# A change to a kernel

A Trainium2 kernel in raw Bass. Each change is traced through the code before it is run; then its result is given, and at the end why.

## The inputs

From the reference program:

~~~python
D_MODEL = 1024
BATCH = 1
SEQ = 512
DEPTH = 1
D_A = 512
HEAD_DIM_A = 128
N_HEADS_A = D_A // HEAD_DIM_A
CHUNK_A = 64
N_HEADS_B = 8
HEAD_DIM_B = 64
D_B = N_HEADS_B * HEAD_DIM_B
IDX_HEADS = 8
IDX_DIM = 64
TOPK_MAX = 256
Q_BLOCK = 128
N_BUCKETS = 32
MAX_DISTANCE = 128
ALPHA = (2 * DEPTH) ** 0.25
BETA = (8 * DEPTH) ** -0.25
LN_EPS = 1e-5
RMS_EPS = 1e-6
SPLITS = [D_A, D_A, D_A, D_A, D_B, D_B, D_B, D_B, IDX_HEADS * IDX_DIM, IDX_DIM, IDX_HEADS, D_MODEL, D_MODEL]
N_IN = sum(SPLITS)
kernel_name = "hgrn2_dsa_gated_hybrid_deepnorm"
_drawn_inputs = setup_inputs
def setup_inputs(seed: int = 0) -> dict:
    key = jax.random.key(seed)
    ks = jax.random.split(key, 12)
    f32 = jnp.float32
    x = jax.random.normal(ks[0], (BATCH, SEQ, D_MODEL), f32)
    w_in = jax.random.normal(ks[1], (DEPTH, D_MODEL, N_IN), f32) * D_MODEL ** -0.5
    b_in = jax.random.normal(ks[2], (DEPTH, N_IN), f32) * 0.02
    w_up_a = jax.random.normal(ks[3], (DEPTH, D_A, D_MODEL), f32) * (D_A ** -0.5) * BETA
    w_up_b = jax.random.normal(ks[4], (DEPTH, D_B, D_MODEL), f32) * (D_B ** -0.5) * BETA
    w_out = jax.random.normal(ks[5], (DEPTH, D_MODEL, D_MODEL), f32) * (D_MODEL ** -0.5) * BETA
    lb_logits = jax.random.normal(ks[6], (DEPTH, D_A), f32) * 0.5
    norm_a_g = 1.0 + 0.02 * jax.random.normal(ks[7], (DEPTH, D_A), f32)
    rel_bias = jax.random.normal(ks[8], (N_BUCKETS, N_HEADS_B), f32) * 0.5
    ln_g = 1.0 + 0.02 * jax.random.normal(ks[9], (DEPTH, D_MODEL), f32)
    ln_b = 0.02 * jax.random.normal(ks[10], (DEPTH, D_MODEL), f32)
    return {"x": x, "w_in": w_in, "b_in": b_in, "w_up_a": w_up_a, "w_up_b": w_up_b, "w_out": w_out,
            "lb_logits": lb_logits, "norm_a_g": norm_a_g, "rel_bias": rel_bias, "ln_g": ln_g, "ln_b": ln_b}
def setup_inputs(seed=0):
    import zlib
    import numpy as np
    out = dict(_drawn_inputs(seed))
    spreads = {}
    factors = {'b_in': 8.0,
     'w_up_b': 2.876,
     'norm_a_g': 8.0,
     'rel_bias': 8.0,
     'ln_g': 2.845,
     'ln_b': 2.92}
    for name, (base, spread) in spreads.items():
        noise = np.random.default_rng([zlib.crc32(name.encode()), seed]).standard_normal(out[name].shape)
        drawn = base * np.exp(spread * noise) if base else spread * noise
        out[name] = __import__('jax').numpy.asarray(drawn.astype(out[name].dtype))
    for name, factor in factors.items():
        out[name] = (out[name] * factor).astype(out[name].dtype)
    return out
~~~

## The kernel

This version passes the check below. Parts that the changes do not touch are left out, as marked.

~~~python
from contextlib import ExitStack
import numpy as np
import concourse.bass as bass
from concourse import mybir
F32 = mybir.dt.float32
F32R = mybir.dt.float32r
I32 = mybir.dt.int32
ALU = mybir.AluOpType
ACT = mybir.ActivationFunctionType
P = 128
D_MODEL, SEQ, DEPTH = 1024, 512, 1
D_A = D_B = 512
HEADS_A, HEADS_B, HEADS_I = 4, 8, 8
TOPK = min(256, SEQ // 4)
BUCKETS, MAX_DISTANCE = 32, 128
ALPHA = (2 * DEPTH) ** 0.25
LN_EPS, RMS_EPS = 1e-5, 1e-6
KT = D_MODEL // P
TB = SEQ // P
UW = 256
QSCALE = 64 ** -0.5
WSCALE = HEADS_I ** -0.5
NEG = -1e30
TAKEN = -3e38
F_FLOOR = -40.0
SEG = 64
NSEG = SEQ // SEG
LEVELS = (64, 32, 16, 8, 4, 2, 1)
UNITS = ["kiwi", "qi0", "qi1", "zb0", "zb1", "za0", "za1", "qb0", "kb0", "vb0", "qb1", "kb1", "vb1",
         "ia0", "ia1", "fa0", "fa1", "qa0", "qa1", "ga0", "ga1", "ga2", "ga3",
         "gb0", "gb1", "up0", "gb2", "up1", "gb3", "up2", "up3"]
NMAIN = len(UNITS)
NOUT = 4
NU = NMAIN + NOUT
COLUMNS = {"qa": 0, "fa": 512, "ia": 1024, "za": 1536, "qb": 2048, "kb": 2560, "vb": 3072, "zb": 3584,
           "qi": 4096, "ki": 4608, "wi": 4672, "ga": 4680, "gb": 5704}
WKI = 64 + HEADS_I
NPROJ = [sum(n != "kiwi" and not n.startswith("up") for n in UNITS[:u]) for u in range(NMAIN + 1)]
DOTS = [(b, h) for b in range(1, TB) for h in range(HEADS_I)]
ITEMS = [(b, 4 * g + h) for g in range(2) for b in range(TB) for h in range(4)]
GROUPS = [(g, b) for g in range(2) for b in range(TB)]
QK0 = len(DOTS)
TREE0 = QK0 + len(ITEMS)
N_CONSTS = 6
T5W = 3 * P
TREE = [("diag", 0), ("diag", 1), ("lv", 0), ("lv", 1), ("128", 0), ("lv", 2),
        ("256", 0), ("lv", 3), ("256", 1), ("lv", 4), ("lv", 5), ("lv", 6)]
NTREE = len(TREE)
Q_DOTS = 4 * 3
Q_ITEM = [39 + 2 * (i // 2) if i < 16 else 55 + 4 * ((i - 16) // 2) // 3 for i in range(len(ITEMS))]
Q_GROUP = [Q_ITEM[4 * n + 3] + 4 for n in range(len(GROUPS))]
Q_PREP = (64, 68)
Q_NEAR = (72, 77)
Q_TREE = (73, 82)
TREE_AT = (0, 0, 1, 1, 2, 2, 3, 3, 4, 4, 5, 6)
Q_MERGE = Q_TREE[1] + 10
LO_DVE = (0, 1) + tuple(range(Q_PREP[0] // 4 + 1, Q_MERGE // 4 + 2))
ROUNDS = TOPK // 8
DMA_SCRATCH, CONST_BYTES, ALIGNED = 4096, 128, 6144
FAR_COPIES = [sum(b >= 2 and h % 4 < 2 for b, h in ITEMS[:i + 1]) for i in range(len(ITEMS))]
def topk_rounds():
    plan = {}
    for b, first, per in ((1, 18, 1.8), (2, 27, 1.8), (3, 36, 1.8)):
        for r in range(ROUNDS):
            plan.setdefault(first + int(r / per), []).append((b, r))
    return plan
def hybrid_kernel(nc, x_t, x_tok, w_units, w_kiwi, b_cols, b_ia, b_vb, lb_cols, g_cols, rel_bias,
                  ln_g, ln_b, one_hot, ident, causal, tree_masks, out):
    with ExitStack() as ctx:
        def sb(name, shape, dt=F32, stack=ctx):
            return stack.enter_context(nc.sbuf_tensor(name, shape, dt))
        def sem(name):
            return ctx.enter_context(nc.semaphore(name))
# ... lines 74 to 99 left out
            cum = sb("cum", [P, HEADS_A, SEQ], stack=s)
# ... lines 101 to 150 left out
        ps = [ctx.enter_context(nc.psum_tensor(f"bank{i}", [P, 512], F32)) for i in range(8)]
# ... lines 152 to 155 left out
        t5_row = nc.dram_tensor("t5_row", [HEADS_B, T5W], F32).ap()
# ... lines 157 to 173 left out
        proj_out = [sem(f"proj_out{j}") for j in range(2)]
        log_full, log_out = sem("log_full"), [sem(f"log_out{j}") for j in range(2)]
        turn_full, turn_out = sem("turn_full"), [sem(f"turn_out{j}") for j in range(2)]
        pv_done, recur_done = sem("pv_done"), sem("recur_done")
        out_out = [sem(f"out_out{j}") for j in range(2)]
        up_out = [sem(f"up_out{j}") for j in range(4)]
        w_idx_done, relu_used, pen_done = sem("w_idx_done"), sem("relu_used"), sem("pen_done")
        logit_pre, exp_done, rcp_done, norm_done = (sem(n) for n in ("logit_pre", "exp_done", "rcp_done", "norm_done"))
        z_sig, gate_a_done = sem("z_sig"), sem("gate_a_done")
        f_dve, f_act, cum_done, k_done = (sem(n) for n in ("forget_dve", "forget_act", "cum_done", "k_done"))
        seg_decay, rl_done, near_done = sem("seg_decay"), sem("rl_done"), sem("near_done")
        reset_set, far_done = sem("reset_set"), sem("far_done")
        dist_end, dist_pool, dist_dve = sem("dist_end"), sem("dist_pool"), sem("dist_dve")
        fac_done, qk_done = sem("fac_done"), sem("qk_done")
        sq_done, rms_done, branch_a = (sem(n) for n in ("sq_done", "rms_done", "branch_a"))
        o_hi_done, o_lo_done = sem("o_hi_done"), sem("o_lo_done")
        mix_done, m_hi_done, m_lo_done = (sem(n) for n in ("mix_done", "m_hi_done", "m_lo_done"))
        y_full, y_aggr = sem("y_full"), sem("y_aggr")
        ln_log, ln_rstd, y_done = sem("ln_log"), sem("ln_rstd"), sem("y_done")
        rounds = topk_rounds()
        def unit_width(u):
            return WKI if u < NMAIN and UNITS[u] == "kiwi" else UW
        def raw(u):
            return kiwi_raw if u == 0 else w_raw[:, u % 2, :].rearrange("p (k n) -> p k n", k=KT)
        def split_target(u, kiwi, over_x, ring):
            if u == 0:
                return kiwi
            if NMAIN <= u < NMAIN + 2:
                c = (u - NMAIN) * UW
                return over_x[:, :, c:c + UW]
            return ring[:, u % 2, :, :]
        def wait_split_target(eng, u):
            gb3, up2, up3 = (UNITS.index(n) for n in ("gb3", "up2", "up3"))
            last = {NMAIN: gb3, NMAIN + 1: gb3, NMAIN + 2: up2, NMAIN + 3: up3}.get(u, u - 2)
            if last >= 1:
                eng.wait_ge(part_done, parts(last, 1))
        def parts(u, i):
            return 2 * u + i if u else 1
        def wait_lo(eng, u, n):
            if u in LO_DVE:
                eng.wait_ge(lo_dve, 4 * LO_DVE.index(u) + n)
            else:
                eng.wait_ge(lo_done, 4 * (u - sum(d < u for d in LO_DVE)) + n)
        def wait_proj_out(eng, name, i):
            eng.wait_ge(proj_out[i], NPROJ[UNITS.index(name)] + 1)
        def wait_log_out(eng, idx):
            eng.wait_ge(log_out[idx % 2], idx // 2 + 1)
        def wait_turn_out(eng, idx):
            eng.wait_ge(turn_out[idx % 2], idx // 2 + 1)
        def wait_tree_out(eng, p):
            wait_log_out(eng, TREE0 + NTREE * (p + 1) - 2)
            wait_log_out(eng, TREE0 + NTREE * (p + 1) - 1)
        def wait_lvl_multiplied(eng, p, lv):
            eng.wait_ge(log_full, TREE0 + NTREE * p + TREE.index(("lv", lv)) + 1)
        def items_at(q):
            return [i for i in range(len(ITEMS)) if Q_ITEM[i] == q]
        def groups_at(q):
            return [n for n in range(len(GROUPS)) if Q_GROUP[n] == q]
        def rows(h):
            return slice(64 * (h % 2), 64 * (h % 2) + 64)
        def queries(b):
            return slice(b * P, b * P + P)
        def tree_at(q):
            return [(p, n) for p in range(2) for n in range(NTREE) if Q_TREE[p] + TREE_AT[n] == q]
        def flat(ap):
            return ap.rearrange("p a t -> p (a t)")
        def groups(tile, h):
            return tile.rearrange("p (n w) -> p n w", w=2 * h)
        def strided(base, dims):
            return bass.AP(base.tensor, base.offset, [list(base.ap[0])] + dims)
        def forget_tiles(p):
            return (dec_1, log_1) if p else (dec, k_c)
        def att_blocks(a, h=None):
            step = SEQ + P
            if h is None:
                return strided(att[:, a, 0, 0:P], [[step, TB], [1, P]])
            return strided(att[:, a, 0, h:P], [[step, TB], [2 * h, 64 // h], [1, h]])
        def z_part(n):
            return (z_b if n < 4 else z_a)[:, n % 4, :]
        def wait_dist(eng, p, lv):
            if lv % 2:
                eng.wait_ge(dist_dve, 3 * p + lv // 2 + 1)
            else:
                eng.wait_ge(dist_pool, 3 * p + lv // 2)
        def part_out_at(q):
            u, i = (q // 4 - 1, 1) if q % 4 == 0 else (q // 4, 0)
            if u < 0 or q % 2 or not UNITS[u][2:].isdigit():
                return None
            return UNITS[u][:2], 2 * int(UNITS[u][2]) + i
        def merged_at(q):
            part = part_out_at(q)
            return part[1] if part and part[0] == "up" else None
        def level_distance(engine, p, lv):
            h = LEVELS[lv]
            c = groups(flat(cum[:, 2 * p:2 * p + 2, :]), h)
            return engine.tensor_tensor(groups(dec[:, lv % 2, :], h), c,
                                        c[:, :, h - 1:h].broadcast_to([P, 2 * SEQ // (2 * h), 2 * h]), ALU.subtract)
# ... lines 271 to 273 left out
            def load_half(u, a):
                c = slice(a * KT // 2 * UW, (a + 1) * KT // 2 * UW)
                sp.dma_start(w_raw[:, u % 2, c], w_units[u - 1][:, c]).then_inc(w_in[u % 2][a], 16)
# ... lines 277 to 307 left out
        def _(pe):
            def split_product(dst, a_hi, a_lo, b_hi, b_lo, first, last):
                nc.tensor.matmul(dst, a_hi, b_hi, start=first, stop=False)
                nc.tensor.matmul(dst, a_hi, b_lo, start=False, stop=False)
                return nc.tensor.matmul(dst, a_lo, b_hi, start=False, stop=last)
            def wait_piece(u, k):
                if k % 2 == 0:
                    wait_lo(pe, u, k // 2 + 1)
                if u == 0:
                    pe.wait_ge(x_lo_done, k + 1)
            def wait_bank(u, i):
                if NPROJ[u]:
                    pe.wait_ge(proj_out[i], NPROJ[u])
# ... lines 321 to 332 left out
                def kiwi(k):
                    wait_piece(0, k)
                    return split_product(kiwi_bank[0:WKI, :], kiwi_hi[:, k, :], kiwi_lo[:, k, :],
                                         x_hi[:, k, :], x_lo[:, k, :], k == 0, k == KT - 1)
                def first_qi(i, k):
                    wait_piece(1, k)
                    c = slice(i * P, i * P + P)
                    return split_product(proj_bank[i][:], w_hi[:, 1, k, c], w_lo[:, 1, k, c],
                                         x_hi[:, k, :], x_lo[:, k, :], k == 0, k == KT - 1)
# ... lines 342 to 368 left out
            def turn_wi():
                pe.wait_ge(wi_done, 1)
                pe.wait_ge(early_in, 32)
                for t in range(TB):
                    mm = nc.tensor.transpose(turn_bank[0][:, t * HEADS_I:(t + 1) * HEADS_I], wi_t[:, queries(t)],
                                             id_sb[64:WKI, 64:WKI])
                mm.then_inc(wi_turned, 1)
# ... lines 376 to 393 left out
            def log_slot(idx):
                if idx >= 2:
                    wait_log_out(pe, idx - 2)
                return log_bank[idx % 2]
# ... lines 398 to 409 left out
            def scores(i):
                b, h = ITEMS[i]
                dst = log_slot(QK0 + i)
                if b == 0 and h % 2 == 0:
                    wait_proj_out(pe, f"qb{h // 4}", h // 2 % 2)
                    wait_proj_out(pe, f"kb{h // 4}", h // 2 % 2)
                n = (b + 1) * P
                nc.tensor.matmul(dst[:, 0:n], q_b[rows(h), h // 2, queries(b)], k_b[rows(h), h // 2, 0:n],
                                 start=True, stop=True).then_inc(log_full, 1)
            def turn_probs(i):
                b, h = ITEMS[i]
                pe.wait_ge(norm_done, i + 1)
                if i >= 2:
                    wait_turn_out(pe, i - 2)
                for c in range(b + 1):
                    mm = nc.tensor.transpose(turn_bank[i % 2][:, queries(c)], prob[:, i % 4, queries(c)], id_sb[:])
                mm.then_inc(turn_full, 1)
# ... lines 427 to 444 left out
            def tree(p, n):
# ... lines 446 to 454 left out
                elif kind == "lv":
                    if m == 0:
                        pe.wait_ge(near_done, 2 * p + 2)
                    else:
                        pe.wait_ge(qk_done, 2 * (6 * p + m))
                    for a in range(2):
                        for t in range(TB):
# ... lines 462 to 474 left out
                elif kind == "128":
                    pe.wait_ge(far_done, 6 * p + 4)
                    for a in range(2):
                        for t in range(2):
                            mm = nc.tensor.matmul(dst[:, queries(2 * a + t)], far[:, 0, a, queries(t)],
                                                  far[:, 1, a, queries(t)], start=True, stop=True)
                else:
                    pe.wait_ge(far_done, 6 * p + 6)
                    for t in range(2):
                        mm = nc.tensor.matmul(dst[:, t * 256:t * 256 + 256], far[:, 2, m, queries(t)],
# ... lines 485 to 497 left out
            def mean_square(h):
                i = len(ITEMS) + h
                pe.wait_ge(sq_done, h + 1)
                wait_turn_out(pe, i - 2)
                nc.tensor.matmul(turn_bank[i % 2][:], ones_sb[:], square[:, h % 2, :], start=True,
                                 stop=True).then_inc(turn_full, 1)
            def side(q):
                if q == 8:
                    turn_wi()
                for i in range(2 * (q - Q_DOTS), 2 * (q - Q_DOTS) + 2):
                    if 0 <= i < len(DOTS):
                        dots(i)
                for i in items_at(q - 3)[::2]:
                    attend(i)
                for i in items_at(q - 2):
                    turn_probs(i)
                for i in items_at(q):
                    scores(i)
                for p, n in tree_at(q):
                    tree(p, n)
                for h in range(HEADS_A):
                    if q == Q_TREE[h // 2] + 8:
                        recur(h)
                    if q == Q_TREE[h // 2] + 9:
                        mean_square(h)
            def t5_table():
                pe.wait_ge(table_in, 32)
                pe.wait_ge(w_idx_done, 1)
                nc.tensor.matmul(turn_bank[0][0:HEADS_B, 0:T5W], rel_sb[:], hot_sb[:], start=True,
                                 stop=True).then_inc(table_full, 1)
# ... lines 528 to 562 left out
        def _(act):
            def round_tiles(u, k):
                nc.scalar.activation(split_target(u, kiwi_hi, x_hi, w_hi)[:, k, :], raw(u)[:, k, :],
                                     ACT.Copy).then_inc(hi_done, 1)
            def split_hi(u, a):
                if u == 0:
                    act.wait_ge(kiwi_in, 16)
                else:
                    act.wait_ge(w_in[u % 2][a], 16 * (u // 2 + u % 2))
                if a == 0:
                    wait_split_target(act, u)
                round_tiles(u, slice(4 * a, 4 * a + 4))
            def round_x(k):
                act.wait_ge(x_in[k], 16)
                nc.scalar.activation(x_hi[:, k, :], x_raw[:, k, :], ACT.Copy).then_inc(x_hi_done, 1)
# ... lines 578 to 624 left out
            def relu(i):
                b, h = DOTS[i]
                act.wait_ge(log_full, i + 1)
                if i >= 2:
                    act.wait_ge(relu_used, i - 1)
                n = (b + 1) * P
                nc.scalar.activation(relus[:, i % 2, 0:n], log_bank[i % 2][:, 0:n], ACT.Relu,
                                     scale=QSCALE).then_inc(log_out[i % 2], 1)
            def softmax_exp(i):
                b, h = ITEMS[i]
                wait_log_out(act, QK0 + i)
                if i >= 4:
                    act.wait_ge(rcp_done, i // 2 - 1)
                n = (b + 1) * P
                nc.scalar.activation(prob[:, i % 4, 0:n], prob[:, i % 4, 0:n], ACT.Exp,
                                     bias=nmax[:, i % 4:i % 4 + 1], scale=-1.0,
                                     accum_out=prob_sum[:, i % 4:i % 4 + 1]).then_inc(exp_done, 1)
            def normalise(i):
                act.wait_ge(rcp_done, i // 2 + 1)
                n = (ITEMS[i][0] + 1) * P
                nc.scalar.activation(prob[:, i % 4, 0:n], prob[:, i % 4, 0:n], ACT.Copy,
                                     scale=prob_rcp[:, i % 4:i % 4 + 1]).then_inc(norm_done, 1)
            def forget(p, n):
                d, log_sig = forget_tiles(p)
                act.wait_ge(f_dve, 4 * p + (1, 1, 2, 2, 4)[n])
                if n in (1, 3):
                    act.wait_ge(f_act, 5 * p + (1, 0, 3)[n - 1])
                if n == 0:
                    if p == 0:
                        act.wait_ge(lb_step, 4)
                        nc.scalar.activation(lb[:, 6, :], lb[:, 5, :], ACT.Ln, bias=1.0, scale=-1.0).then_inc(lb_log, 1)
                    nc.scalar.activation(d[:, 0, :], d[:, 0, :], ACT.Exp).then_inc(f_act, 1)
                elif n == 1:
                    nc.scalar.activation(d[:, 0, :], d[:, 0, :], ACT.Ln, bias=1.0).then_inc(f_act, 1)
                elif n == 2:
                    nc.scalar.activation(d[:, 1, :], d[:, 1, :], ACT.Exp, scale=-1.0).then_inc(f_act, 1)
                elif n == 3:
                    act.wait_ge(lb_log, 1)
                    for a in range(2):
                        c = slice(a * SEQ, a * SEQ + SEQ)
                        nc.scalar.activation(d[:, 1, c], d[:, 1, c], ACT.Ln, bias=1.0,
                                             scale=lb[:, 5, 2 * p + a:2 * p + a + 1]).then_inc(f_act, 1)
                else:
                    for a in range(2):
                        nc.scalar.activation(k_a[:, 2 * p + a, :], log_sig[:, 1, a * SEQ:a * SEQ + SEQ], ACT.Exp,
                                             bias=lb[:, 6, 2 * p + a:2 * p + a + 1]).then_inc(k_done, 1)
            def near_factors(p):
                act.wait_ge(cum_done, 2 * (p + 1))
                cp = cum[:, 2 * p:2 * p + 2, :]
                if p:
                    wait_lvl_multiplied(act, 0, 0)
                    act.wait_ge(far_done, 6)
                else:
                    act.wait_ge(reset_set, 1)
                nc.scalar.activation(far_g[:], cp[:, :, SEG - 1::SEG], ACT.Exp).then_inc(seg_decay, 1)
                ends = cp[:, :, SEG - 1::SEG]
                for dst, src in ((far_f[:, 0, :, 0:4:2], ends[:, :, 1:8:4]), (far_f[:, 1, :, 1:4:2], ends[:, :, 2:8:4]),
                                 (far_f[:, 2, :, 2:3], ends[:, :, 3:4]), (far_f[:, 3, :, 1:2], ends[:, :, 4:5])):
                    nc.scalar.activation(dst, src, ACT.Exp).then_inc(seg_decay, 1)
                nc.scalar.activation(q_r[:], cp, ACT.Exp).then_inc(rl_done, 1)
                act.wait_ge(dist_end, p + 1)
                nc.scalar.activation(k_l[:], k_l[:], ACT.Exp).then_inc(rl_done, 1)
            def level_factors(p, lv):
                wait_dist(act, p, lv)
                h = LEVELS[lv]
                v = groups(dec[:, lv % 2, :], h)
                nc.scalar.activation(v[:, :, h:2 * h], v[:, :, h:2 * h], ACT.Exp).then_inc(fac_done, 1)
                nc.scalar.activation(v[:, :, 0:h], v[:, :, 0:h], ACT.Exp, scale=-1.0).then_inc(fac_done, 1)
            def tree_copy(p, n):
                kind, m = TREE[n]
                if kind == "diag" or (kind == "lv" and m >= 2):
                    return
                idx = TREE0 + NTREE * p + n
                act.wait_ge(log_full, idx + 1)
                bank = log_bank[idx % 2]
                if kind == "lv":
                    for d in range(2):
                        wait_log_out(act, TREE0 + NTREE * p + d)
                    h = LEVELS[m]
                    for row, col in ((0, 0),) if m == 0 else ((0, 0), (64, 32)):
                        keys = slice(row, row + h)
                        src = bank[keys, :].rearrange("p (a t n) -> p a t n", a=2, t=TB)[:, :, :, col:col + h]
                        base = att[keys, 0, 0, row + h:row + 2 * h]
                        ins = nc.scalar.activation(strided(base, [[TB * SEQ, 2], [SEQ + P, TB], [1, h]]), src, ACT.Copy)
                elif kind == "128":
                    for a in range(2):
                        ins = nc.scalar.activation(
                            strided(att[:, a, 0, P:2 * P], [[2 * (SEQ + P), 2], [1, P]]),
                            bank[:, 2 * a * P:2 * a * P + 2 * P].rearrange("p (t n) -> p t n", t=2), ACT.Copy)
                else:
                    ins = nc.scalar.activation(att[:, m, 0:2, 2 * P:SEQ],
                                               bank[:].rearrange("p (t n) -> p t n", t=2), ACT.Copy)
                ins.then_inc(log_out[idx % 2], 1)
            def squares(h):
                act.wait_ge(recur_done, h + 1)
                if h >= 2:
                    act.wait_ge(branch_a, h - 1)
                nc.scalar.activation(square[:, h % 2, :], out_bank[h % 2][:], ACT.Square).then_inc(sq_done, 1)
            def inverse_rms(h):
                i = len(ITEMS) + h
                act.wait_ge(turn_full, i + 1)
                nc.scalar.activation(square[:, h % 2, :], turn_bank[i % 2][:], ACT.Ln,
                                     bias=eps[:, 0:1]).then_inc(turn_out[i % 2], 1)
                wait_turn_out(act, i)
                nc.scalar.activation(square[:, h % 2, :], square[:, h % 2, :], ACT.Exp,
                                     scale=-0.5).then_inc(rms_done, 1)
            def round_merged(m):
                act.wait_ge(mix_done, m + 1)
                nc.scalar.activation(m_hi[:, m, :], mix[:, m % 2, :], ACT.Copy).then_inc(m_hi_done, 1)
            def side(q):
                for i in range(2 * (q - Q_DOTS), 2 * (q - Q_DOTS) + 2):
                    if 0 <= i < len(DOTS):
                        relu(i)
                for i in items_at(q):
                    softmax_exp(i)
                for i in items_at(q):
                    normalise(i)
                for p in range(2):
                    at = q - Q_PREP[p]
                    if at == 0:
                        forget(p, 0)
                        forget(p, 1)
                    if at == 1:
                        forget(p, 2)
                        forget(p, 3)
                    if at == 2:
                        forget(p, 4)
                    if q == Q_NEAR[p] - 1:
                        near_factors(p)
                for p in range(2):
                    for lv in {0: (1,), 1: (2, 3), 2: (4,), 3: (5,), 4: (6,)}.get(q - Q_TREE[p], ()):
                        level_factors(p, lv)
                for p, n in tree_at(q):
                    tree_copy(p, n)
                for h in range(HEADS_A):
                    if q == Q_TREE[h // 2] + 8:
                        squares(h)
                    if q == Q_TREE[h // 2] + 9:
                        inverse_rms(h)
            nc.scalar.preload_act_table_set("sigmoid_and_others")
            act.dma_start(kiwi_raw[:].rearrange("p k n -> p (k n)"), w_kiwi).then_inc(kiwi_in, 16)
            act.dma_start(bias[:], b_cols).then_inc(early_in, 16)
            act.dma_start(id_sb[:], ident).then_inc(early_in, 16)
# ... lines 768 to 832 left out
        def _(dve):
            steps = [0]
            def link(ins):
                steps[0] += 1
                ins.then_inc(dve_step, 1)
                dve.wait_ge(dve_step, steps[0])
            def split_x(k):
                dve.wait_ge(x_hi_done, k + 1)
                nc.vector.tensor_tensor(x_lo[:, k, :], x_raw[:, k, :], x_hi[:, k, :].bitcast(F32),
                                        ALU.subtract).then_inc(x_lo_done, 1)
            def lower_bound():
                nc.vector.tensor_tensor(lb[:, 1, :], lb[:, 0, :], lb[:, 0, :], ALU.subtract).then_inc(lb_step, 1)
                dve.wait_ge(lb_exp, 1)
                nc.vector.reciprocal(lb[:, 3, :], lb[:, 2, :]).then_inc(lb_step, 1)
                dve.wait_ge(lb_step, 2)
                nc.vector.tensor_tensor(lb[:, 4, :], lb[:, 2, :], lb[:, 3, :], ALU.mult).then_inc(lb_step, 1)
                dve.wait_ge(lb_step, 3)
                nc.vector.tensor_tensor(lb[:, 5, :], lb[:, 4, :], lb[:, 4, :], ALU.subtract).then_inc(lb_step, 1)
                dve.wait_ge(lb_step, 4)
            def turn_t5(h):
                dve.wait_ge(t5_in, 16)
                src = t5_turned[:, h:h + 4, 2 * P - 1:2 * P]
                nc.vector.tensor_copy(t5[:, h:h + 4, :], strided(src, [[2 * P, 4], [-1, 2 * P]])).then_inc(t5_done, 1)
            def leave_bank(u, i):
                name = UNITS[u]
                kind = name[:2]
                if name == "kiwi" and i == 0:
                    dve.wait_ge(k_hi_done, 1)
                    dve.wait_ge(wi_done, 1)
                    nc.vector.scalar_tensor_tensor(out=k_lo2[0:64, :], in0=kiwi_bank[0:64, :],
                                                   scalar=bias[0:64, 2 * u:2 * u + 1], in1=k_hi2[0:64, :].bitcast(F32),
                                                   op0=ALU.add, op1=ALU.subtract).then_inc(kiwi_out, 1)
                    dve.wait_ge(kiwi_out, 1)
                    nc.vector.tensor_copy(k_lo2[64:P, :], k_lo2[0:64, :]).then_inc(k_twice, 1)
# ... lines 867 to 891 left out
            def scale_w():
                dve.wait_ge(wi_turned, 1)
                nc.vector.tensor_scalar(
                    w_idx[:], turn_bank[0][:, 0:TB * HEADS_I].rearrange("p (t h) -> p t h", t=TB),
                    WSCALE, None, ALU.mult).then_inc(w_idx_done, 1)
# ... lines 897 to 915 left out
            def topk_round(b, r):
                link(nc.vector.max(best8[:], score[b][:]))
                link(nc.vector.match_replace(score[b][:], best8[:], score[b][:], TAKEN))
                if r == ROUNDS - 1:
                    nc.vector.tensor_scalar(pen[b][:], score[b][:], TAKEN, NEG, ALU.not_equal,
                                            ALU.mult).then_inc(pen_done, 1)
            def move_probs(i):
                b, h = ITEMS[i]
                dve.wait_ge(turn_full, i + 1)
                if i >= 4:
                    dve.wait_ge(pv_done, i - 3)
                n = (b + 1) * P
                nc.vector.tensor_copy(prob_t[:, i % 4, 0:n], turn_bank[i % 2][:, 0:n]).then_inc(turn_out[i % 2], 1)
# ... lines 929 to 941 left out
            def invert_sums(i):
                dve.wait_ge(exp_done, i + 2)
                if i >= 4:
                    dve.wait_ge(norm_done, i - 2)
                pair = slice(i % 4, i % 4 + 2)
                nc.vector.reciprocal(prob_rcp[:, pair], prob_sum[:, pair]).then_inc(rcp_done, 1)
            def gate_group(n):
                g, b = GROUPS[n]
                dve.wait_ge(pv_done, 4 * n + 4)
                if n == 0:
                    for name in ("zb0", "zb1"):
                        wait_proj_out(dve, name, 0)
                        wait_proj_out(dve, name, 1)
                z = z_b[:, 2 * g:2 * g + 2, queries(b)]
                nc.vector.tensor_tensor(z, out_bank[n % 2][:, 0:2 * P].rearrange("p (c t) -> p c t", c=2), z,
                                        ALU.mult).then_inc(out_out[n % 2], 1)
            def forget(p, n):
                f = flat(cum[:, 2 * p:2 * p + 2, :])
                d, logs = forget_tiles(p)
                log_sig = logs[:, 0, :]
                if n == 0:
                    if p:
                        dve.wait_ge(pv_done, len(ITEMS))
                    wait_proj_out(dve, f"fa{p}", 0)
                    wait_proj_out(dve, f"fa{p}", 1)
                    nc.vector.scalar_tensor_tensor(out=d[:, 0, :], in0=f, scalar=-1.0, in1=f, op0=ALU.mult,
                                                   op1=ALU.min).then_inc(f_dve, 1)
                    nc.vector.tensor_scalar(d[:, 1, :], f, F_FLOOR, None, ALU.max).then_inc(f_dve, 1)
                elif n == 1:
                    dve.wait_ge(f_act, 5 * p + 2)
                    nc.vector.scalar_tensor_tensor(out=log_sig, in0=f, scalar=0.0, in1=d[:, 0, :], op0=ALU.min,
                                                   op1=ALU.subtract).then_inc(f_dve, 1)
                    dve.wait_ge(f_dve, 4 * p + 3)
                    nc.vector.tensor_tensor(logs[:, 1, :], log_sig, f, ALU.subtract).then_inc(f_dve, 1)
                else:
                    dve.wait_ge(f_dve, 4 * p + 4)
                    dve.wait_ge(f_act, 5 * p + 5)
                    link(nc.vector.tensor_tensor(log_sig, log_sig, d[:, 1, :], ALU.add))
                    dve.wait_ge(reset_set, 3)
                    for a in range(2):
                        nc.vector.tensor_tensor_scan(cum[:, 2 * p + a, :], reset[:], log_sig[:, a * SEQ:a * SEQ + SEQ],
                                                     0.0, ALU.mult, ALU.add).then_inc(cum_done, 1)
            def near_products(p):
                dve.wait_ge(rl_done, 2 * p + 2)
                dve.wait_ge(k_done, 2 * (p + 1))
                wait_proj_out(dve, f"qa{p}", 0)
                wait_proj_out(dve, f"qa{p}", 1)
                nc.vector.tensor_tensor(q_r[:], q_r[:], q_a[:, 2 * p:2 * p + 2, :], ALU.mult).then_inc(near_done, 1)
                nc.vector.tensor_tensor(k_l[:], k_l[:], k_a[:, 2 * p:2 * p + 2, :], ALU.mult).then_inc(near_done, 1)
            def far_factors(p):
                dve.wait_ge(seg_decay, 5 * (p + 1))
                for dst, x, y in ((far_f[:, 2, :, 1:2], far_f[:, 2, :, 2:3], far_g[:, :, 2:3]),
                                  (far_f[:, 3, :, 2:3], far_f[:, 3, :, 1:2], far_g[:, :, 5:6]),
                                  (far_f[:, 2, :, 0:1], far_f[:, 2, :, 1:2], far_g[:, :, 1:2]),
                                  (far_f[:, 3, :, 3:4], far_f[:, 3, :, 2:3], far_g[:, :, 6:7])):
                    link(nc.vector.tensor_tensor(dst, x, y, ALU.mult))
            def far_products_128(p):
                dve.wait_ge(near_done, 2 * p + 2)
                if p:
                    dve.wait_ge(log_full, TREE0 + NTREE)
                for kind, (src, quad0) in enumerate(((k_l, 0), (q_r, 2))):
                    for a in range(2):
                        s4 = src[:, a, :].rearrange("p (b s t) -> p b s t", b=2, t=SEG)[:, :, quad0:quad0 + 2, :]
                        f4 = far_f[:, kind, a, :].rearrange("p (b s) -> p b s", b=2)
                        nc.vector.tensor_tensor(far[:, kind, a, :].rearrange("p (b s t) -> p b s t", b=2, t=SEG), s4,
                                                f4.unsqueeze(3).broadcast_to([P, 2, 2, SEG]),
                                                ALU.mult).then_inc(far_done, 1)
            def far_products_256(p):
                for kind, (src, half) in enumerate(((k_l, 0), (q_r, 256)), 2):
                    s4 = src[:, :, half:half + 256].rearrange("p a (s t) -> p a s t", t=SEG)
                    nc.vector.tensor_tensor(far[:, kind, :, :].rearrange("p a (s t) -> p a s t", t=SEG), s4,
                                            far_f[:, kind, :, :].unsqueeze(3).broadcast_to([P, 2, 4, SEG]),
                                            ALU.mult).then_inc(far_done, 1)
            def distance(p, lv):
                if lv > 1:
                    dve.wait_ge(qk_done, 2 * (6 * p + lv - 2))
                level_distance(nc.vector, p, lv).then_inc(dist_dve, 1)
            def level_products(p, lv):
                h = LEVELS[lv]
                ring = (lv - 1) % 2
                dve.wait_ge(fac_done, 2 * (6 * p + lv))
                if lv > 2:
                    wait_lvl_multiplied(dve, p, lv - 2)
                elif p:
                    wait_lvl_multiplied(dve, 0, lv + 4)
                v = groups(dec[:, lv % 2, :], h)
                q = groups(flat(q_a[:, 2 * p:2 * p + 2, :]), h)
                k = groups(flat(k_a[:, 2 * p:2 * p + 2, :]), h)
                nc.vector.tensor_tensor(flat(q_c[:, ring]).rearrange("p (n t) -> p n t", t=h), v[:, :, h:2 * h],
                                        q[:, :, h:2 * h], ALU.mult).then_inc(qk_done, 1)
                nc.vector.tensor_tensor(groups(k_c[:, ring, :], h)[:, :, 0:h], v[:, :, 0:h], k[:, :, 0:h],
                                        ALU.mult).then_inc(qk_done, 1)
            def tree_place(p, n):
                kind, m = TREE[n]
                if kind in ("128", "256") or (kind == "lv" and m < 2):
                    return
                idx = TREE0 + NTREE * p + n
                bank = log_bank[idx % 2]
                dve.wait_ge(log_full, idx + 1)
                if kind == "diag":
                    if p:
                        dve.wait_ge(recur_done, m + 1)
                    else:
                        dve.wait_ge(k_done, 4)
                    nc.vector.tensor_tensor(att_blocks(m), bank[:].rearrange("p (t n) -> p t n", t=TB),
                                            id_sb[:].unsqueeze(1).broadcast_to([P, TB, P]),
                                            ALU.mult).then_inc(log_out[idx % 2], 1)
                    return
                h = LEVELS[m]
                link_level(p, m)
                for a in range(2):
                    src = strided(bank[:, a * 256:a * 256 + 256], [[64, TB], [h, 64 // h], [1, h]])
                    mask = strided(masks_sb[:, m - 2, :], [[0, TB], [h, 64 // h], [1, h]])
                    ins = nc.vector.copy_predicated(att_blocks(a, h), mask, src)
                ins.then_inc(log_out[idx % 2], 1)
            def link_level(p, lv):
                wait_log_out(dve, TREE0 + NTREE * p + TREE.index(("lv", lv - 1)))
            def gate_branch_a(h):
                dve.wait_ge(rms_done, h + 1)
# ... lines 1061 to 1068 left out
            def split_lo(u, j):
                dve.wait_ge(hi_done, 2 * u + j // 2 + 1)
                k = slice(2 * j, 2 * j + 2)
                nc.vector.tensor_tensor(split_target(u, kiwi_lo, x_lo, w_lo)[:, k, :], raw(u)[:, k, :],
                                        split_target(u, kiwi_hi, x_hi, w_hi)[:, k, :].bitcast(F32),
                                        ALU.subtract).then_inc(lo_dve, 1)
            def split_branches(j):
                z = z_a if j < 2 else z_b
                dve.wait_ge(branch_a, HEADS_A)
                dve.wait_ge(o_hi_done, j + 1)
                nc.vector.tensor_tensor(flat(o_lo[:, 2 * j:2 * j + 2, :]), flat(z[:, 2 * j % 4:2 * j % 4 + 2, :]),
                                        flat(o_hi[:, 2 * j:2 * j + 2, :]).bitcast(F32),
                                        ALU.subtract).then_inc(o_lo_done, 1)
            def merge(m):
                u = UNITS.index(f"up{m // 2}")
# ... lines 1084 to 1097 left out
                nc.vector.tensor_tensor(m_lo[:, m, :], mx, m_hi[:, m, :].bitcast(F32),
                                        ALU.subtract).then_inc(m_lo_done, 1)
            def residual(t, half):
                c = slice(half * 512, half * 512 + 512)
                dve.wait_ge(y_full, TB * half + t + 1)
                dve.wait_ge(res_in[t], 16)
                link(nc.vector.scalar_tensor_tensor(out=y_sb[:, t, c], in0=x_res[:, t, c], scalar=ALPHA,
                                                    in1=y_bank[half][t][:], op0=ALU.mult, op1=ALU.add))
                link(nc.vector.bn_stats(stats[:, t, half, :], y_sb[:, t, c]))
            def side(q):
# ... lines 1108 to 1121 left out
                for i in items_at(q):
                    logits(i)
                for b, r in rounds.get(q, ()):
                    topk_round(b, r)
                for i in items_at(q)[::2]:
                    invert_sums(i)
                if u and u + 1 in LO_DVE:
                    for piece in ((), (0,), (1, 2), (3,))[j]:
                        split_lo(u + 1, piece)
                for p in range(2):
                    if q in (Q_PREP[p], Q_PREP[p] + 1, Q_PREP[p] + 2):
                        forget(p, q - Q_PREP[p])
                    if q == Q_NEAR[p]:
                        near_products(p)
                    if q == Q_NEAR[p] + 1:
                        far_factors(p)
                for p in range(2):
                    at = q - Q_TREE[p]
                    if at == -1:
                        distance(p, 1)
                    if at == 1:
                        level_products(p, 2)
                        far_products_128(p)
                    if at == 2:
                        level_products(p, 3)
                        distance(p, 5)
                    if at == 3:
                        level_products(p, 4)
                    if at == 4:
                        level_products(p, 5)
                    if at == 5:
                        level_products(p, 6)
                for p, n in tree_at(q):
                    tree_place(p, n)
                for p in range(2):
                    at = q - Q_TREE[p]
                    if at == 0:
                        level_products(p, 1)
                        distance(p, 3)
                    if at == 2:
                        far_products_256(p)
                for h in range(HEADS_A):
                    if q == Q_TREE[h // 2] + 9:
                        gate_branch_a(h)
                if Q_MERGE <= q < Q_MERGE + 4:
                    split_branches(q - Q_MERGE)
                m = merged_at(q)
                if m is not None:
                    merge(m)
            split_lo(0, 0)
            split_x(0)
            split_lo(0, 1)
            split_x(1)
# ... lines 1175 to 1215 left out
        def _(pool):
            nc.gpsimd.memset(ones_sb[:], 1.0 / P)
            nc.gpsimd.memset(eps[:, 0:1], RMS_EPS)
            nc.gpsimd.memset(eps[:, 1:2], LN_EPS).then_inc(pool_set, 1)
            def split_lo(u, j):
                pool.wait_ge(hi_done, 2 * u + j // 2 + 1)
                k = slice(2 * j, 2 * j + 2)
                nc.gpsimd.tensor_tensor(split_target(u, kiwi_lo, x_lo, w_lo)[:, k, :], raw(u)[:, k, :],
                                        split_target(u, kiwi_hi, x_hi, w_hi)[:, k, :].bitcast(F32),
                                        ALU.subtract).then_inc(lo_done, 1)
            def bias_and_penalty(i):
                b, h = ITEMS[i]
                if i == 0:
                    pool.wait_ge(consts_in, 16 * N_CONSTS)
                if h % 4 == 0:
                    pool.wait_ge(t5_done, h // 4 + 1)
                if h == 0 and b:
                    pool.wait_ge(pen_done, b)
                if i >= 2:
                    wait_log_out(pool, QK0 + i - 2)
                n = (b + 1) * P
                if b >= 2 and h % 4 < 2:
                    nc.gpsimd.tensor_copy(logit[:, i % 2, 0:n - 2 * P], pen[b][:, 0:n - 2 * P]).then_inc(logit_far, 1)
                band = min(n, 2 * P)
                nc.gpsimd.tensor_tensor(logit[:, i % 2, n - band:n], t5[:, h, 2 * P - band:],
                                        pen[b][:, n - band:] if b else causal_sb[:], ALU.add).then_inc(logit_pre, 1)
            def make_reset():
                pool.wait_ge(pen_done, TB - 1)
                nc.gpsimd.memset(far_f[:], 1.0).then_inc(reset_set, 1)
                nc.gpsimd.memset(reset[:], 1.0).then_inc(reset_set, 1)
                pool.wait_ge(reset_set, 2)
                nc.gpsimd.memset(reset[:, 0:SEQ:SEG], 0.0).then_inc(reset_set, 1)
            def end_distance(p):
                pool.wait_ge(cum_done, 2 * (p + 1))
                if p:
                    pool.wait_ge(far_done, 6)
                    wait_lvl_multiplied(pool, 0, 0)
                c = flat(cum[:, 2 * p:2 * p + 2, :]).rearrange("p (s t) -> p s t", t=SEG)
                nc.gpsimd.tensor_tensor(flat(k_l[:]).rearrange("p (s t) -> p s t", t=SEG),
                                        c[:, :, SEG - 1:SEG].broadcast_to([P, 2 * NSEG, SEG]), c,
                                        ALU.subtract).then_inc(dist_end, 1)
            def distance(p, lv):
                if lv == 2 and p == 0:
                    pool.wait_ge(cum_done, 2)
                elif lv == 2:
                    pool.wait_ge(qk_done, 12)
                else:
                    pool.wait_ge(qk_done, 2 * (6 * p + lv - 2))
                level_distance(nc.gpsimd, p, lv).then_inc(dist_pool, 1)
            def side(q):
                j = q % 4
                u = q // 4 + 1
                if u >= 2 and u not in LO_DVE:
                    for piece in ((0,), (1, 2), (3,), ())[j]:
                        split_lo(u, piece)
                if q == Q_ITEM[0] - 1:
                    bias_and_penalty(0)
                    bias_and_penalty(1)
                for i in items_at(q):
                    if i + 2 < len(ITEMS):
                        bias_and_penalty(i + 2)
                if q == Q_PREP[0] - 1:
                    make_reset()
                for p in range(2):
                    if q == Q_NEAR[p] - 1:
                        end_distance(p)
                    at = q - Q_TREE[p]
                    if at == -1:
                        distance(p, 2)
                    if at == 1:
                        distance(p, 4)
                    if at == 3:
                        distance(p, 6)
            for q in range(4 * NMAIN):
                side(q)
            for u in range(NMAIN + 1, NU):
                for j in range(4):
                    split_lo(u, j)
def t5_one_hot():
    d = np.arange(T5W) - (P - 1)
    exact = BUCKETS // 2
    large = exact + (np.log(np.maximum(d, 1).astype(np.float32) / np.float32(exact))
                     / np.float32(np.log(MAX_DISTANCE / exact)) * (BUCKETS - exact)).astype(np.int32)
    bucket = np.where(d < exact, np.maximum(d, 0), np.minimum(large, BUCKETS - 1))
    hot = np.zeros((BUCKETS, T5W), np.float32)
    hot[bucket, np.arange(T5W)] += 1.0
    hot[BUCKETS - 1] -= 1.0
    return hot
def tree_level_masks():
    key, n = np.arange(P)[:, None], np.arange(64)[None, :]
    return np.stack([(key // (2 * h) == n // h) & (key % (2 * h) < h) for h in LEVELS[2:]], 1).astype(np.int32)
def kernel(**inputs):
# ... lines 1308 to 1311 left out
    def unit(rows_by_tile):
        return rows_by_tile.reshape(KT, P, -1).transpose(1, 0, 2).reshape(P, -1)
# ... lines 1314 to 1341 left out
    args = [nc.dram_tensor(f"in_{k}", v.shape, mybir.dt.from_np(v.dtype), kind="ExternalInput").ap()
            for k, v in arrays.items()]
    out = nc.dram_tensor("out_0", (TB, P, D_MODEL), F32, kind="ExternalOutput").ap()
# ... lines 1345 to 1348 left out
~~~

## The check

Each version is built for the chip and then run in the instruction-level simulator with its race detector on. The run must end, and the outputs must be finite and agree with the reference within bounds. A version can fail by a data race, a semaphore race, a deadlock, NaN or inf, wrong values, a read of memory that it has not written, or a refusal by the build. The simulator fills memory that was never written with NaN and refuses most reads of bytes that still belong to an earlier tile.

## Change 1, to the kernel above

~~~diff
--- before.py
+++ after.py
@@ -43,16 +43,16 @@
 TREE0 = QK0 + len(ITEMS)
 N_CONSTS = 6
 T5W = 3 * P
-TREE = [("diag", 0), ("diag", 1), ("lv", 0), ("lv", 1), ("128", 0), ("lv", 2),
-        ("256", 0), ("lv", 3), ("256", 1), ("lv", 4), ("lv", 5), ("lv", 6)]
+TREE = [("diag", 0), ("diag", 1), ("lv", 0), ("lv", 1), ("lv", 2), ("128", 0),
+        ("lv", 3), ("256", 0), ("lv", 4), ("256", 1), ("lv", 5), ("lv", 6)]
 NTREE = len(TREE)
 Q_DOTS = 4 * 3
 Q_ITEM = [39 + 2 * (i // 2) if i < 16 else 55 + 4 * ((i - 16) // 2) // 3 for i in range(len(ITEMS))]
 Q_GROUP = [Q_ITEM[4 * n + 3] + 4 for n in range(len(GROUPS))]
 Q_PREP = (64, 68)
-Q_NEAR = (72, 77)
+Q_NEAR = (72, 78)
 Q_TREE = (73, 82)
-TREE_AT = (0, 0, 1, 1, 2, 2, 3, 3, 4, 4, 5, 6)
+TREE_AT = (0, 0, 1, 1, 2, 3, 3, 4, 4, 5, 5, 6)
 Q_MERGE = Q_TREE[1] + 10
 LO_DVE = (0, 1) + tuple(range(Q_PREP[0] // 4 + 1, Q_MERGE // 4 + 2))
 ROUNDS = TOPK // 8
@@ -183,7 +183,7 @@
         f_dve, f_act, cum_done, k_done = (sem(n) for n in ("forget_dve", "forget_act", "cum_done", "k_done"))
         seg_decay, rl_done, near_done = sem("seg_decay"), sem("rl_done"), sem("near_done")
         reset_set, far_done = sem("reset_set"), sem("far_done")
-        dist_end, dist_pool, dist_dve = sem("dist_end"), sem("dist_pool"), sem("dist_dve")
+        dist_end, dist_done = sem("dist_end"), sem("dist_done")
         fac_done, qk_done = sem("fac_done"), sem("qk_done")
         sq_done, rms_done, branch_a = (sem(n) for n in ("sq_done", "rms_done", "branch_a"))
         o_hi_done, o_lo_done = sem("o_hi_done"), sem("o_lo_done")
@@ -251,10 +251,7 @@
         def z_part(n):
             return (z_b if n < 4 else z_a)[:, n % 4, :]
         def wait_dist(eng, p, lv):
-            if lv % 2:
-                eng.wait_ge(dist_dve, 3 * p + lv // 2 + 1)
-            else:
-                eng.wait_ge(dist_pool, 3 * p + lv // 2)
+            eng.wait_ge(dist_done, 6 * p + lv)
         def part_out_at(q):
             u, i = (q // 4 - 1, 1) if q % 4 == 0 else (q // 4, 0)
             if u < 0 or q % 2 or not UNITS[u][2:].isdigit():
@@ -752,7 +749,7 @@
                     if q == Q_NEAR[p] - 1:
                         near_factors(p)
                 for p in range(2):
-                    for lv in {0: (1,), 1: (2, 3), 2: (4,), 3: (5,), 4: (6,)}.get(q - Q_TREE[p], ()):
+                    for lv in range(max(1, q - Q_TREE[p] + 2), min(6, q - Q_TREE[p] + 2) + 1):
                         level_factors(p, lv)
                 for p, n in tree_at(q):
                     tree_copy(p, n)
@@ -1012,10 +1009,19 @@
                     nc.vector.tensor_tensor(far[:, kind, :, :].rearrange("p a (s t) -> p a s t", t=SEG), s4,
                                             far_f[:, kind, :, :].unsqueeze(3).broadcast_to([P, 2, 4, SEG]),
                                             ALU.mult).then_inc(far_done, 1)
+            def end_distance(p):
+                if p:
+                    dve.wait_ge(far_done, 6)
+                    wait_lvl_multiplied(dve, 0, 0)
+                c = flat(cum[:, 2 * p:2 * p + 2, :]).rearrange("p (s t) -> p s t", t=SEG)
+                dve.wait_ge(cum_done, 2 * (p + 1))
+                nc.vector.tensor_tensor(flat(k_l[:]).rearrange("p (s t) -> p s t", t=SEG),
+                                        c[:, :, SEG - 1:SEG].broadcast_to([P, 2 * NSEG, SEG]), c,
+                                        ALU.subtract).then_inc(dist_end, 1)
             def distance(p, lv):
-                if lv > 1:
+                if lv > 2:
                     dve.wait_ge(qk_done, 2 * (6 * p + lv - 2))
-                level_distance(nc.vector, p, lv).then_inc(dist_dve, 1)
+                level_distance(nc.vector, p, lv).then_inc(dist_done, 1)
             def level_products(p, lv):
                 h = LEVELS[lv]
                 ring = (lv - 1) % 2
@@ -1131,6 +1137,8 @@
                 for p in range(2):
                     if q in (Q_PREP[p], Q_PREP[p] + 1, Q_PREP[p] + 2):
                         forget(p, q - Q_PREP[p])
+                    if q == Q_NEAR[p] - 1:
+                        end_distance(p)
                     if q == Q_NEAR[p]:
                         near_products(p)
                     if q == Q_NEAR[p] + 1:
@@ -1139,18 +1147,11 @@
                     at = q - Q_TREE[p]
                     if at == -1:
                         distance(p, 1)
-                    if at == 1:
-                        level_products(p, 2)
-                        far_products_128(p)
-                    if at == 2:
-                        level_products(p, 3)
-                        distance(p, 5)
-                    if at == 3:
-                        level_products(p, 4)
-                    if at == 4:
-                        level_products(p, 5)
-                    if at == 5:
-                        level_products(p, 6)
+                        distance(p, 2)
+                    if 1 <= at <= 5:
+                        level_products(p, at + 1)
+                    if 1 <= at <= 3:
+                        distance(p, at + 3)
                 for p, n in tree_at(q):
                     tree_place(p, n)
                 for p in range(2):
@@ -1159,6 +1160,8 @@
                         level_products(p, 1)
                         distance(p, 3)
                     if at == 2:
+                        far_products_128(p)
+                    if at == 3:
                         far_products_256(p)
                 for h in range(HEADS_A):
                     if q == Q_TREE[h // 2] + 9:
@@ -1245,23 +1248,6 @@
                 nc.gpsimd.memset(reset[:], 1.0).then_inc(reset_set, 1)
                 pool.wait_ge(reset_set, 2)
                 nc.gpsimd.memset(reset[:, 0:SEQ:SEG], 0.0).then_inc(reset_set, 1)
-            def end_distance(p):
-                pool.wait_ge(cum_done, 2 * (p + 1))
-                if p:
-                    pool.wait_ge(far_done, 6)
-                    wait_lvl_multiplied(pool, 0, 0)
-                c = flat(cum[:, 2 * p:2 * p + 2, :]).rearrange("p (s t) -> p s t", t=SEG)
-                nc.gpsimd.tensor_tensor(flat(k_l[:]).rearrange("p (s t) -> p s t", t=SEG),
-                                        c[:, :, SEG - 1:SEG].broadcast_to([P, 2 * NSEG, SEG]), c,
-                                        ALU.subtract).then_inc(dist_end, 1)
-            def distance(p, lv):
-                if lv == 2 and p == 0:
-                    pool.wait_ge(cum_done, 2)
-                elif lv == 2:
-                    pool.wait_ge(qk_done, 12)
-                else:
-                    pool.wait_ge(qk_done, 2 * (6 * p + lv - 2))
-                level_distance(nc.gpsimd, p, lv).then_inc(dist_pool, 1)
             def side(q):
                 j = q % 4
                 u = q // 4 + 1
@@ -1276,16 +1262,6 @@
                         bias_and_penalty(i + 2)
                 if q == Q_PREP[0] - 1:
                     make_reset()
-                for p in range(2):
-                    if q == Q_NEAR[p] - 1:
-                        end_distance(p)
-                    at = q - Q_TREE[p]
-                    if at == -1:
-                        distance(p, 2)
-                    if at == 1:
-                        distance(p, 4)
-                    if at == 3:
-                        distance(p, 6)
             for q in range(4 * NMAIN):
                 side(q)
             for u in range(NMAIN + 1, NU):
~~~

### Trace

1. The diff, hunk by hunk.
 - `TREE`, `TREE_AT`: "128"/"256" swap places with lv2, lv3 and lv4, so `log_bank` parities change. `Q_NEAR` becomes (72, 78).
 - `dist_pool`, `dist_dve` become one `dist_done`; `wait_dist` waits for `6 * p + lv`.
 - ACT `side`: one `level_factors` per q, from a range.
 - DVE gains `end_distance` (`cum`, `k_l`, `dist_end`); `distance` waits only for `lv > 2`.
 - DVE `side`: `end_distance` at `Q_NEAR[p] - 1`, distances 1 and 2 at -1, 4 to 6 at 1 to 3; `far_products_128` at 2, `far_products_256` at 3.
 - Pool loses `end_distance`, `distance` and their calls.

2. Distance ring, p=0. `Q_TREE[0]` is 73. DVE issues distances 1, 2 at q=72, 3 at 73, 4 at 74, 5 at 75, 6 at 76. One engine makes all increments of `dist_done`, and each level adds one, so value lv means levels 1..lv. For p=1, six are already counted, so `6 * p + lv` fits. Does the ACT range give the right levels? At q=71 it is range(1, 1), empty; q=72 gives lv1, 73 lv2, 74 lv3, 75 lv4, 76 lv5, 77 lv6; q=78 gives range(7, 7), empty. Each level is asked for once.

3. Who orders writes into `dec[:, lv % 2, :]`? Distances 1 and 2 have no wait of their own. For p=0, forget used `dec`; DVE waited `f_act` 5 and linked the add reading `d[:, 1, :]`, and `f_dve` 4 covers the earlier readers. `cum` is covered by `dve.wait_ge(cum_done, 2 * (p + 1))` in `end_distance` at q=71. The Trainium skill's Vector engine page warns that its DRAIN does not make a same-engine read-after-write safe; that wait supplies the needed semaphore. Distances 3..6 follow `qk_done` 2, 4, 6, 8, which mark the products that read the same half.

4. Do distances (1,1) and (1,2) at q=81 overwrite live data? The last readers are `level_products(0, 5)` and `(0, 6)` at q=77 and 78. The removed Pool code waited `qk_done` 12 here. DVE at q=79 places ("lv", 6), waiting for a `log_full` that PE raises only after `qk_done` 12. Both halves are free through that chain.

5. Factors and products. `level_products(0, 1)` at q=73 needs `fac_done` 2, from ACT at q=72, which needs `dist_done` 1, from DVE at q=72. Middle: product 3 at q=75 needs `fac_done` 6 from ACT at 74, needing distance 3 from DVE at 73. Last: product 6 at q=78 needs `fac_done` 12 from ACT at 77, needing distance 6 from DVE at 76. Every link points backwards.

6. Ring of `q_c`, `k_c`. Product 3 waits lv1's `log_full` (n=3, PE q=74); product 4 lv2 (n=4, PE 75); 5 lv3 (n=6, PE 76); 6 lv4 (n=8, PE 77). For p=1, products 1 and 2 wait lv5 and lv6 of p=0. The helper uses `TREE.index`, so the swap is followed. `k_c` served as forget's logs; ACT's reads end at `k_done` 2, waited in `near_products(0)` at q=72.

7. Tree slots. `TREE0` is 24+32=56, so slot parity is n's parity. Bank 0 holds diag0, lv0, lv2, lv3, lv4, lv5; bank 1 holds diag1, lv1, 128, 256, 256, lv6. `log_slot` waits idx-2. By hand: n=5 at q=76 needs n=3 out (ACT 74) and `far_done` 4 (DVE end of 75); n=7 at 77 needs n=5 out (ACT 76) and `far_done` 6 (DVE end of 76); n=9 at 78 needs n=7 out (ACT 77); n=11 at 79 needs n=9 out (ACT 78). The alternating owners of one `log_out` counter are therefore serialised through PE, so a count is met by only one release.

8. `att` order. lv2 is now n=4: DVE waits lv1's release (n=3), while its `log_full` follows PE's wait for lv0's release (n=2). Both ACT writers precede it. The "128" blocks start at `P:2 * P` and "256" at `2 * P:SEQ`, off the diagonal blocks that DVE writes. For p=1, ACT's lv0 copy waits both diag releases, and those wait `recur_done`. `wait_tree_out` on n=10 and n=11 still covers n=9: lv6's product needs n=9's release first. The bodies of `tree` and `recur` are left out, `tree`'s partly and `recur`'s wholly.

9. `k_l` moved to DVE. First write at q=71, then ACT's Exp after `dist_end` 1, then `near_products(0)` after `rl_done` 2. For p=1, does DVE wait for its own later work? `end_distance(1)` runs at q=77 and needs `far_done` 6, raised by `far_products_256(0)` at the end of q=76: four increments at 75, two at 76. With the old 77 in `Q_NEAR` the call would fall at q=76, ahead of it; 78 closes this. PE's read of `k_l` is closed by lv0's `log_full` at q=74.

10. `q_r`, `far_f`, `far_g` for p=1: ACT `near_factors(1)` at q=77 waits `far_done` 6 and lv0, covering all p=0 readers. `near_products(1)` follows at 78, `far_factors(1)` at 79. `far_products_128(1)` at q=84 waits `log_full` 68, so PE is done with `far`; the 256 form at 85 inherits that.

11. A new same-q dependence: ACT at q=77 waits for DVE's `end_distance(1)`, which follows `split_lo(20, 0)`, which needs `hi_done` 41 from ACT. q=81 repeats it with `split_lo(21, 0)` before distance (1,1). The placing of ACT's `split_hi` is among the omitted lines, so this cannot be closed from print; if ACT issues that half before its side work at that q, there is no cycle. At q=71 piece 3 stands in the same position. No printed line shows a cycle.

12. Legality and Pool. The new DVE `tensor_tensor` takes two SBUF fp32 inputs, both from `cum` at the same start partition, so the Vector page's different-quadrant hang does not apply. Pool keeps `make_reset`; its removed waits guarded only the removed writes. Its `far_f` memset is guarded at ACT by `reset_set` 1. For earlier use of the same bytes, DVE has waited `pv_done` for all items in `forget(1, 0)` at q=68, before q=71.

13. Weighing: the riskiest access is `end_distance(1)` rewriting `k_l` on the engine that also produces `far_done`; `Q_NEAR` 78 and `dve.wait_ge(far_done, 6)` close it. The residual doubt is the unseen place of `split_hi` at q=77 and 81. No fault follows from the printed lines, so the forecast is a pass, with deadlock the likeliest alternative.

Verdict before the run: it passes the check (chance of passing: 86 in 100).

### Result

The version passed the check. It also gave the right result on a Trainium2 chip.

## Why change 1 passed

A near version deadlocked:

~~~text
DeadlockException: Deadlock detected!
simulate(): machine quiescent with 29 timeline(s) still parked — deadlock:
  core 0 I-126: parked on SemWait { wait: SyncWait { sync_type: semaphore, id: 144, ant_name: Some("lo_dve"), wait_mode: sem_ge_imm, wait_value: Some(24), wait_reg: None }, receive_overhead_ns: 0 }
  core 0 I-1912: parked on SemWait { wait: SyncWait { sync_type: semaphore, id: 150, ant_name: Some("log_out1"), wait_mode: sem_ge_imm, wait_value: Some(31), wait_reg: None }, receive_overhead_ns: 12 }
[cut]
~~~

From that version to this one:

~~~diff
--- before.py
+++ after.py
@@ -51,5 +51,5 @@
 Q_GROUP = [Q_ITEM[4 * n + 3] + 4 for n in range(len(GROUPS))]
 Q_PREP = (64, 68)
-Q_NEAR = (72, 77)
+Q_NEAR = (72, 78)
 Q_TREE = (73, 82)
 TREE_AT = (0, 0, 1, 1, 2, 3, 3, 4, 4, 5, 5, 6)
~~~

The riskiest place is `end_distance(1)`, moved to DVE, which also makes every `far_done` increment. It waits `dve.wait_ge(far_done, 6)`: four come from `far_products_128(0)` at q=75 and two from `far_products_256(0)`, late in q=76. With `Q_NEAR = (72, 78)` the call falls at q=77, after both.

The deciding rule is that an in-order queue cannot pass a wait whose increments stand later on it. The order is in the code; the PSUM page gives VectorE a strict FIFO.

In the near version, 77 puts the call at q=76, in the first `p` loop, ahead of `far_products_256(0)` in the last. The count stops at 4 and DVE waits for itself. `near_factors(1)` on ACT, also at q=76, waits `far_done` 6 before `tree_copy` of n=5. The parked `log_out1` 31 fits that: 31 is idx 61, n=5, which PE needs for n=7. `lo_dve` 24 is the last piece of unit 20, due from DVE at q=79 if its omitted `u` and `j` are `q // 4` and `q % 4`. The two parked lines shown are therefore likely consequences; the `far_done` wait is not among them, the list being cut.

In the passing kernel before the change, `end_distance` was on Pool, so its wait did not stand on DVE's queue, and `far_products_256(0)` was issued a step earlier, at q=75.

The trace in hindsight. Step 9 decided it: it put `far_products_256(0)` at the end of q=76, `end_distance(1)` at q=77, and named 78 as what closes the self-wait, which the near version's deadlock bears out. Step 11 rested on the omitted placing of `split_hi` (and on DVE's `u`, also omitted); the pass settles that no cycle arises there. Step 8 noted that `tree` is left out partly and `recur` wholly, and the race-free run settles that doubt for the simulated program.

To carry over. When a block that waits on a semaphore moves onto the in-order engine that makes its increments, list that engine's issue order, including order within one step, and check that every counted increment is issued before the wait.
